# A change to a kernel

A Trainium2 kernel in raw Bass. Each change is traced through the code before it is run; then its result is given, and at the end why.

## The inputs

From the reference program:

~~~python
D_MODEL = 2048
BATCH = 1
SEQ = 256
DEPTH = 2
CHUNK = 64
D_MIX = D_MODEL
N_MIXERS = 4
GROUP_W = D_MIX // N_MIXERS
LRU_HEADS = 4
LRU_BLOCK = GROUP_W // LRU_HEADS
LRU_CONV = 4
LRU_C = 8.0
SCONV_W = 3
GLA_HEADS = 4
GLA_DK = GROUP_W // (2 * GLA_HEADS)
GLA_DV = GROUP_W // GLA_HEADS
GLA_RANK = 16
GLA_TAU = 16.0
ATT_HEADS = 4
ATT_HD = GROUP_W // ATT_HEADS
ATT_PREV_CHUNKS = 8
ATT_BAND = ATT_PREV_CHUNKS + 1
REL_CLIP = 256
N_GROUPS = 4
EXPERTS_PER_GROUP = 4
N_EXPERTS = N_GROUPS * EXPERTS_PER_GROUP
TOP_K = 2
D_EXPERT = D_MODEL // 4
LN_EPS = 1e-5
RMS_EPS = 1e-6
DN_ALPHA = (2 * DEPTH) ** 0.25
DN_BETA = (8 * DEPTH) ** -0.25
IN_SPLITS = (GROUP_W, GROUP_W,
             GROUP_W, GROUP_W, GROUP_W,
             GLA_HEADS * GLA_DK, GLA_HEADS * GLA_DK, GROUP_W, GROUP_W, GLA_RANK,
             GROUP_W, GROUP_W, GROUP_W)
D_IN = sum(IN_SPLITS)
SPLIT_POINTS = tuple(int(p) for p in np.cumsum(IN_SPLITS)[:-1])
~~~

The reference program's inputs, by name, type and shape:

~~~text
x: float32 [1, 256, 2048]
ln0_g: float32 [2048]
ln0_b: float32 [2048]
w_in: float32 [2, 2048, 5648]
conv_a_w: float32 [2, 4, 512]
conv_a_b: float32 [2, 512]
lru_wa: float32 [2, 4, 128, 128]
lru_ba: float32 [2, 512]
lru_wx: float32 [2, 4, 128, 128]
lru_bx: float32 [2, 512]
lru_lam: float32 [2, 512]
conv_b_w: float32 [2, 3, 512]
gla_wa2: float32 [2, 16, 256]
gla_ba2: float32 [2, 256]
gla_norm_w: float32 [2, 512]
att_rel_bias: float32 [2, 4, 513]
w_out: float32 [2, 2048, 2048]
ln1_g: float32 [2, 2048]
ln1_b: float32 [2, 2048]
w_rg: float32 [2, 2048, 4]
b_rg: float32 [2, 4]
w_re: float32 [2, 2048, 16]
b_re: float32 [2, 16]
w_gate: float32 [2, 16, 2048, 512]
w_up: float32 [2, 16, 2048, 512]
w_down: float32 [2, 16, 512, 2048]
ln2_g: float32 [2, 2048]
ln2_b: float32 [2, 2048]
~~~

## The kernel

This version passes the check below. Parts that the changes do not touch are left out, as marked.

~~~python
from contextlib import ExitStack
import numpy as np
import concourse.bass as bass
from concourse import mybir
F32 = mybir.dt.float32
I32 = mybir.dt.int32
U32 = mybir.dt.uint32
ALU = mybir.AluOpType
ACT = mybir.ActivationFunctionType
AX = mybir.AxisListType
P = 128
BLK = 64
KB = 256
SLOTS = 3
HALVES = 2 * SLOTS
BIG = 3.0e38
NEG = -1.0e30
W_IN = [("dq", 4112), ("dk", 4624), ("dv", 5136), ("cqk", 2560), ("cv", 3072), ("cg", 3584),
        ("ax", 0), ("ag", 512), ("bc", 1536), ("bh", 2048), ("bb", 1024)]
C_A = 4096
RANK = 16
ROWS = {"conv_a_w": (0, 16), "conv_a_b": (16, 4), "lru_ba": (20, 4), "lru_bx": (24, 4), "lru_lam": (28, 4),
        "conv_b_w": (32, 12), "gla_ba2": (44, 2), "gla_norm_w": (46, 4)}
NROWS = 50
class Signal:
    def __init__(self, sem, per_layer):
        self.sem, self.per_layer = sem, per_layer
    def at(self, layer, k):
        return layer * self.per_layer + k
def trunk(nc, x, ln0_g, ln0_b, w_in, conv_a_w, conv_a_b, lru_wa, lru_ba, lru_wx, lru_bx, lru_lam, conv_b_w,
          gla_wa2, gla_ba2, gla_norm_w, att_rel_bias, w_out, ln1_g, ln1_b, w_rg, b_rg, w_re, b_re,
          w_gate, w_up, w_down, ln2_g, ln2_b, out):
    _, T, D = x.shape
    L, E = w_gate.shape[0], w_gate.shape[1]
    F = w_gate.shape[3]
    KD = D // P
    KF = F // P
    NT = T // P
    CH = 64
    NC = T // CH
    HEADS = 4
    G = w_rg.shape[2]
    NR = G + E
    S = 2 * T
    SP_ = S + BLK
    N_IN = len(W_IN)
    N_OUT = D // 512
    FIRST_E = N_IN + N_OUT
    PER_SLOT = (FIRST_E + 3 * E) // SLOTS
    assert (FIRST_E + 3 * E) % SLOTS == 0 and FIRST_E % SLOTS == 0 and T == 256 and D == 2048 and F == 512
    ALPHA = float((2 * L) ** 0.25)
    LN_EPS, RMS_EPS = 1e-5, 1e-6
    LRU_C, TAU = 8.0, 16.0
    ctx = ExitStack()
    with ctx:
        def sb(name, shape, dt=F32):
            return ctx.enter_context(nc.sbuf_tensor(name, shape, dt))
        def semaphore(name):
            return ctx.enter_context(nc.semaphore(name))
        def signal(name, per_layer):
            return Signal(semaphore(name), per_layer)
        ring = sb("ring", [P, SLOTS, KD * 512])
        h = sb("h", [P, NT, D])
        arena = sb("arena", [P, 88 * KB])
        def area(kib, words):
            return arena[:, kib * KB:kib * KB + words]
        def unit(kib):
            return area(kib, 1024)
        def blocks(ap, n):
            return ap.rearrange("p (b t) -> p b t", b=n)
        hT = area(0, KD * T).rearrange("p (k t) -> p k t", k=KD)
        mixT = area(16, KD * T).rearrange("p (k t) -> p k t", k=KD)
        a_qT, a_kT, a_v, a_H = unit(32), unit(36), unit(40), unit(44)
        a_P = blocks(area(48, HEADS * 384), HEADS)
        a_PT = blocks(area(54, HEADS * 384), HEADS)
        c_qk, c_v, c_g = unit(60), unit(64), unit(68)
        c_bcum, c_t1 = area(72, 512), area(74, 512)
        c_qd, c_ki, c_ke = area(76, 512), area(78, 512), area(80, 512)
        c_aT = area(82, T)[0:RANK, :]
        c_wa2 = area(83, 256)[0:RANK, :]
        c_wca = area(84, KD * RANK).rearrange("p (k r) -> p k r", k=KD)
        c_keT = area(86, 512).rearrange("p (t c) -> p t c", t=NT)
        c_scT = blocks(unit(32), 8)
        c_state = area(36, 3 * 256).rearrange("p (n b v) -> p n b v", n=3, b=2)
        c_sq, c_rs = unit(44), unit(48)
        r_x, r_g, r_u, r_r, r_i = unit(52), unit(56), unit(60), unit(40), unit(76)
        r_w = area(80, 1024).rearrange("p (m h j) -> p m h j", m=2, h=HEADS)
        r_t = unit(32)
        b_c, b_h, b_cv, b_p = unit(64), unit(68), unit(72), unit(36)
        gb1 = area(72, 2 * D).rearrange("p (m n) -> p m n", m=2)
        xgT = area(0, KD * SP_).rearrange("p (k s) -> p k s", k=KD)
        yT = area(36, KD * SP_).rearrange("p (k s) -> p k s", k=KD)
        ySort = area(0, 4 * D).rearrange("p (b n) -> p b n", b=4)
        hot = area(36, 2 * S).rearrange("p (t s) -> p t s", t=NT)
        hotw = area(40, 2 * S).rearrange("p (t s) -> p t s", t=NT)
        xe = area(72, KD * BLK).rearrange("p (k s) -> p k s", k=KD)
        hmid = area(76, KF * BLK).rearrange("p (f s) -> p f s", f=KF)
        sgate = area(77, KF * BLK).rearrange("p (f s) -> p f s", f=KF)
        pw = area(78, 4 * T).rearrange("p (b t) -> p b t", b=4)
        gb2 = area(56, 2 * D).rearrange("p (m n) -> p m n", m=2)
        par_rows = area(32, P)
        ident, ones, before, anti = sb("ident", [P, P]), sb("ones", [P, P]), sb("before", [P, P]), sb("anti", [P, P])
        causal = sb("causal", [P, P])
        lo_row, hi_row = sb("lo_row", [1, P]), sb("hi_row", [1, P])
        par = sb("par", [P, L, NROWS])
        cs, csn = sb("cs", [P, L, 4]), sb("csn", [P, L, 4])
        cur, cur_cs = sb("cur", [P, NROWS]), sb("cur_cs", [P, 2, 4])
        cur_ln = sb("cur_ln", [P, 2, 2, KD])
        sp = sb("sp", [P, 4, L * 4])
        lnc = sb("lnc", [P, 1 + 2 * L, 2, KD])
        wr = area(52, KD * NR).rearrange("p (k n) -> p k n", k=KD)
        br = area(54, NR)
        desc = sb("desc", [P, 4])
        slot_iota = sb("slot_iota", [P, S], mybir.dt.int16)
# ... lines 115 to 119 left out
        def small(at, shape):
            n = int(np.prod(shape))
            ap = arena[:, 48 * KB + at:48 * KB + at + n]
            if len(shape) == 2:
                return ap.rearrange("p (a b) -> p a b", b=shape[1])
            return ap.rearrange("p (a b c) -> p a b c", b=shape[1], c=shape[2])
# ... lines 126 to 131 left out
        M = small(192, (3, NT, 16))
# ... lines 133 to 137 left out
        ps = ctx.enter_context(nc.psum_tensor("ps", [P, 8, 512], F32))
        def banks(b, n):
            return ps[:, b:b + n, :].rearrange("p b n -> p (b n)")
        def slab(slot):
            return ring[:, slot, :].rearrange("p (k n) -> p k n", k=KD)
        def slab_down(slot):
            return ring[:, slot, :].rearrange("p (k n) -> p k n", k=KF)
        slab_loaded = [[semaphore(f"slab_loaded_{s}{i}") for i in range(2)] for s in range(SLOTS)]
        half_used = semaphore("half_used")
        x_loaded, par_loaded, lnc_loaded = semaphore("x_loaded"), semaphore("par_loaded"), semaphore("lnc_loaded")
# ... lines 148 to 150 left out
        gb0_loaded = semaphore("gb0_loaded")
        gb1_loaded, gb2_loaded = signal("gb1_loaded", 32), signal("gb2_loaded", 32)
        stored = semaphore("stored")
        consts = semaphore("consts")
        par_T, par_ready = semaphore("par_T"), semaphore("par_ready")
        sp_in, sp_exp, cs_ready = semaphore("sp_in"), semaphore("sp_exp"), semaphore("cs_ready")
        var_ready, std_ready, xn_ready = (semaphore(n) for n in ("var_ready", "std_ready", "xn_ready"))
        xnT_done, hT_act, hT_dve = (semaphore(n) for n in ("xnT_done", "hT_act", "hT_dve"))
        h_ready = semaphore("h_ready")
# ... lines 160 to 165 left out
            signal(n, 1) for n in ("ca_done", "ca_evac", "la_done", "la_abs", "la_ln", "bc_ready"))
        exps_ready, qk_ready, bl_ready, dec_ready = (signal(n, 1) for n in ("exps_ready", "qk_ready", "bl_ready", "dec_ready"))
        ke_T, ke_evac, gsc_done, gsc_evac = (signal(n, 1) for n in ("ke_T", "ke_evac", "gsc_done", "gsc_evac"))
        kv_done, state_ready, go_done, sq_ready, ms_done, ms_sqrt, gla_done = (
            signal(n, 1) for n in ("kv_done", "state_ready", "go_done", "sq_ready", "ms_done", "ms_sqrt", "gla_done"))
        u_ready, gates_done, sig_ready, at_ready, om_ready, mult_ready, lru_done, gates_free = (
            signal(n, 1) for n in ("u_ready", "gates_done", "sig_ready", "at_ready", "om_ready", "mult_ready",
                                   "lru_done", "gates_free"))
        mixb_ready = signal("mixb_ready", 2)
        logits_done, ex_in, ex_ready, m_ready, ranks_done, tab_ready, hot_ready = (
            signal(n, 1) for n in ("logits_done", "ex_in", "ex_ready", "m_ready", "ranks_done", "tab_ready", "hot_ready"))
        pwT_done, pw_ready = (signal(n, 1) for n in ("pwT_done", "pw_ready"))
        cur_ready = semaphore("cur_ready")
        gath_done = signal("gath_done", KD)
        gath_act, gath_dve = signal("gath_act", KD // 2), signal("gath_dve", KD // 2)
        xe_ready, gu_done, sg_ready, hm_ready, y_done, y_evac = (
            semaphore(n) for n in ("xe_ready", "gu_done", "sg_ready", "hm_ready", "y_done", "y_evac"))
        yS_done = signal("yS_done", 16)
        yS_act, yS_dve = signal("yS_act", 8), signal("yS_dve", 8)
        sc_done, ffn_add = signal("sc_done", 2 * N_OUT), signal("ffn_add", 2 * N_OUT)
        block = ctx.enter_context(nc.Block())
        def expert_row(eng, row, e):
            hi = {0: S, 1: T // BLK, 2: 4096}[row]
            return eng.value_load(tabi[0:1, row, bass.ds(e, 1)], min_val=1 if row == 1 else 0, max_val=hi)
        def bank_order(head):
            return (head % 2) * 2 + head // 2
        def block_start(first, j):
            return nc.s_assert_within(first + j * BLK, 0, S, skip_runtime_bounds_check_because=
                                      "a block starts at or before its expert's last slot")
        @block.sync
        def _(sp_eng):
            eng = sp_eng
            def load(l, slab_index, slot, halves):
                eng.wait_ge(half_used, l * (2 * (FIRST_E + 3 * E)) + (2 * slab_index + 2))
                for i, (dst, src) in enumerate(halves):
                    eng.dma_start(dst, src()).then_inc(slab_loaded[slot][i], 16)
            eng.dma_start(h[:], x[0].rearrange("(t p) n -> p t n", p=P)).then_inc(x_loaded, 16)
            with eng.Fori(0, L) as l:
                for s, (_, c0) in enumerate(W_IN):
                    src = w_in[bass.ds(l, 1), :, c0:c0 + 512].rearrange("o (p k) n -> p (o k) n", k=KD)
                    eng.wait_ge(half_used, l * (2 * (FIRST_E + 3 * E)) + (2 * s + 2))
                    for i in (1, 0):
                        eng.dma_start(slab(s % SLOTS)[:, 8 * i:8 * i + 8, :], src[:, 8 * i:8 * i + 8, :]
                                      ).then_inc(slab_loaded[s % SLOTS][i], 16)
                for c in range(N_OUT):
                    s = N_IN + c
                    src = w_out[bass.ds(l, 1), :, c * 512:c * 512 + 512].rearrange("o (k p) n -> p (o k) n", p=P)
                    load(l, s, s % SLOTS, [(slab(s % SLOTS)[:, 8 * i:8 * i + 8, :], lambda i=i: src[:, 8 * i:8 * i + 8, :])
                                           for i in range(2)])
                with eng.Fori(0, E) as e:
                    for m, w in enumerate((w_gate, w_up)):
                        src = w.rearrange("l e d f -> (l e) d f")[bass.ds(l * E + e, 1)].rearrange(
                            "o (p k) n -> p (o k) n", k=KD)
                        load(l, FIRST_E + 3 * e + m, m, [(slab(m)[:, 8 * i:8 * i + 8, :], lambda i=i: src[:, 8 * i:8 * i + 8, :])
                                                         for i in range(2)])
                    src = w_down.rearrange("l e f d -> (l e) f d")[bass.ds(l * E + e, 1)].rearrange(
                        "o (k p) n -> p (o k) n", p=P)
                    load(l, FIRST_E + 3 * e + 2, 2, [(slab_down(2)[:, 2 * i:2 * i + 2, :], lambda i=i: src[:, 2 * i:2 * i + 2, :])
                                                     for i in range(2)])
            eng.wait_ge(h_ready, NT * (1 + 2 * L))
            eng.dma_start(out[0].rearrange("(t p) n -> p t n", p=P), h[:]).then_inc(stored, 16)
            eng.wait_ge(stored, 16)
        @block.gpsimd
        def _(eng):
            for t in (ident, before, anti, lo_row, hi_row):
                eng.memset(t[:], 0.0)
            eng.memset(causal[:], 1.0)
            eng.memset(ones[:], 1.0)
            eng.memset(carry[:], 0.0)
            eng.drain()
            eng.memset(lo_row[:, 0:CH], NEG)
            eng.memset(hi_row[:, CH:P], 1.0)
            eng.affine_select(out=ident[:], in_=ident[:], compare_op=ALU.not_equal, fill=1.0, base=0,
                              pattern=[[-1, P]], channel_multiplier=1)
            eng.affine_select(out=anti[:], in_=anti[:], compare_op=ALU.not_equal, fill=1.0, base=-(P - 1),
# ... lines 241 to 245 left out
            eng.iota(slot_iota[:], pattern=[[1, S]], base=0, channel_multiplier=0,
                     allow_small_or_imprecise_dtypes=True)
            eng.iota(desc[:], pattern=[[-1, 4]], base=4, channel_multiplier=0,
                     allow_small_or_imprecise_dtypes=True)
            eng.drain()
            eng.affine_select(out=causal[:, CH:P], in_=causal[:, CH:P], compare_op=ALU.is_ge, fill=0.0, base=-CH,
                              pattern=[[0, CH]], channel_multiplier=1).then_inc(consts, 1)
            def affine_h(gb_loaded, gb_value, gb, read_done, read_value, before_last=()):
                eng.wait_ge(gb_loaded, gb_value)
                eng.wait_ge(read_done, read_value)
                for t in range(NT):
                    eng.tensor_tensor(h[:, t, :], h[:, t, :], gb[:, 0, :], ALU.mult)
                eng.drain()
                for sem, value in before_last:
                    eng.wait_ge(sem, value)
                for t in range(NT):
                    eng.tensor_tensor(h[:, t, :], h[:, t, :], gb[:, 1, :], ALU.add).then_inc(h_ready, 1)
            affine_h(gb0_loaded, 32, gb2, xnT_done, 8)
            with eng.Fori(0, L) as l:
# ... lines 265 to 268 left out
                with eng.Fori(0, E) as e:
                    first, n, g0 = expert_row(eng, 0, e), expert_row(eng, 1, e), expert_row(eng, 2, e)
                    with eng.Fori(0, n) as j:
                        eng.wait_ge(gu_done, g0 + j + 1)
                        eng.tensor_copy(xe, xgT[:, :, bass.ds(block_start(first, j), BLK)]).then_inc(xe_ready, 1)
                affine_h(gb2_loaded.sem, gb2_loaded.at(l, 32), gb2, xnT_done, (2 * l + 3) * 8)
        def norm_T_dyn(eng, l, second):
            eng.wait_ge(var_ready, 2 * l + 2 + second)
            eng.activation(rstd[:, :, 0], rstd[:, :, 1], ACT.Sqrt).then_inc(std_ready, 1)
            for c in range(0, 8, 2):
                eng.wait_ge(xnT_done, (2 * l + 1 + second) * 8 + c + 1)
                for k in (2 * c, 2 * c + 1):
                    last = eng.activation(hT[:, k, :], ps[:, c, (k % 2) * T:(k % 2) * T + T], ACT.Identity,
                                          bias=cur_ln[:, second, 1, k:k + 1],
                                          scale=cur_ln[:, second, 0, k:k + 1])
                last.then_inc(hT_act, 1)
        @block.scalar
        def _(eng):
# ... lines 287 to 302 left out
            for m, v in enumerate((ln0_g, ln0_b)):
                eng.dma_start(gb2[:, m, :], v.rearrange("(o n) -> o n", o=1).to_broadcast([P, D])).then_inc(gb0_loaded, 16)
            eng.drain().then_inc(y_evac, 1)
            eng.wait_ge(sp_in, 1)
            eng.activation(sp[:, 1, :], sp[:, 1, :], ACT.Exp).then_inc(sp_exp, 1)
            def norm_T(n, which, base):
                eng.wait_ge(var_ready, base + 1)
                eng.activation(rstd[:, :, 0], rstd[:, :, 1], ACT.Sqrt).then_inc(std_ready, 1)
                for c in range(0, 8, 2):
                    eng.wait_ge(xnT_done, base * 8 + c + 1)
                    for k in (2 * c, 2 * c + 1):
                        last = eng.activation(hT[:, k, :], ps[:, c, (k % 2) * T:(k % 2) * T + T], ACT.Identity,
                                              bias=lnc[:, which, 1, k:k + 1], scale=lnc[:, which, 0, k:k + 1])
                    last.then_inc(hT_act, 1)
            eng.wait_ge(lnc_loaded, 16 * 2 * (1 + 2 * L))
            norm_T(0, 0, 0)
            with eng.Fori(0, L) as l:
                eng.wait_ge(h_ready, (2 * l + 1) * NT)
                for m in range(1):
                    rb = att_rel_bias[bass.ds(l, 1)]
                    src = bass.AP(tensor=rb.tensor, offset=rb.offset + P + 1,
                                  ap=[[1, P], [att_rel_bias.shape[2], HEADS], [1, T]])
                    eng.dma_start(blocks(a_H, HEADS), src).then_inc(small_loaded.sem, 16)
                eng.dma_start(c_wa2, gla_wa2[bass.ds(l, 1)].rearrange("o r c -> (o r) c")).then_inc(small_loaded.sem, 16)
                eng.dma_start(c_wca, w_in[bass.ds(l, 1), :, C_A:C_A + RANK].rearrange("o (p k) n -> p (o k) n", k=KD)
                              ).then_inc(small_loaded.sem, 16)
                dest = {"dq": a_qT, "dk": a_kT, "dv": a_v, "cqk": c_qk, "cv": c_v, "cg": c_g, "ax": r_x, "ag": r_g,
                        "bc": b_c, "bh": b_h}
                def evacuate(s, func=ACT.Copy, scale=1.0):
                    d = dest[W_IN[s][0]]
                    for i in range(2):
                        eng.wait_ge(acc_full.sem, acc_full.at(l, 2 * s + i + 1))
                        eng.activation(d[:, i * 512:i * 512 + 512], ps[:, i, :], func, scale=scale
                                       ).then_inc(z_evac.sem, 1)
# ... lines 337 to 348 left out
                eng.wait_ge(att_pT.sem, att_pT.at(l, 1))
                eng.activation(a_PT, ps[:, 2:6, 0:384], ACT.Copy).then_inc(att_pTs.sem, 1)
                eng.wait_ge(ca_done.sem, ca_done.at(l, 1))
                eng.activation(c_aT, ps[0:RANK, 6, 0:T], ACT.Copy).then_inc(ca_evac.sem, 1)
                evacuate(5, ACT.Silu)
                eng.wait_ge(att_o.sem, att_o.at(l, 1))
# ... lines 355 to 367 left out
                eng.wait_ge(ke_T.sem, ke_T.at(l, 1))
                eng.activation(c_keT.rearrange("p t c -> p (t c)"), ps[:, 3, :], ACT.Copy).then_inc(ke_evac.sem, 1)
                evacuate(7, ACT.Gelu_apprx_tanh)
                eng.wait_ge(go_done.sem, go_done.at(l, 1))
                eng.activation(c_sq, banks(4, 2), ACT.Square).then_inc(sq_ready.sem, 1)
                for m, w in enumerate((lru_wa, lru_wx)):
                    eng.dma_start(r_w[:, m, :, :], w[bass.ds(l, 1)].rearrange("o h i j -> i (o h) j")
                                  ).then_inc(lru_loaded.sem, 16)
                eng.wait_ge(ms_done.sem, ms_done.at(l, 1))
                eng.activation(c_rs, banks(2, 2), ACT.Identity, bias=RMS_EPS, scale=1.0 / P)
                eng.drain()
                eng.activation(c_rs, c_rs, ACT.Sqrt).then_inc(ms_sqrt.sem, 1)
# ... lines 380 to 382 left out
                eng.wait_ge(gates_done.sem, gates_done.at(l, 1))
                for m, (dst, name) in enumerate(((r_r, "lru_ba"), (r_i, "lru_bx"))):
                    for b in range(4):
                        col = ROWS[name][0] + b
                        last = eng.activation(dst[:, b * T:b * T + T], banks(2 + 4 * m, 2)[:, b * T:b * T + T],
                                              ACT.Sigmoid, bias=cur[:, col:col + 1])
                last.then_inc(gates_free.sem, 1)
# ... lines 390 to 402 left out
                eng.wait_ge(lru_done.sem, lru_done.at(l, 1))
                for m, v in enumerate((ln1_g, ln1_b)):
                    eng.dma_start(gb1[:, m, :], v[bass.ds(l, 1)].to_broadcast([P, D])).then_inc(gb1_loaded.sem, 16)
                eng.dma_start(wr[:, :, 0:G], w_rg[bass.ds(l, 1)].rearrange("o (p k) g -> p (o k) g", k=KD)
                              ).then_inc(router_loaded.sem, 16)
                eng.dma_start(wr[:, :, G:NR], w_re[bass.ds(l, 1)].rearrange("o (p k) g -> p (o k) g", k=KD)
                              ).then_inc(router_loaded.sem, 16)
                eng.dma_start(br[:, 0:G], b_rg[bass.ds(l, 1)].to_broadcast([P, G])).then_inc(router_loaded.sem, 16)
                eng.dma_start(br[:, G:NR], b_re[bass.ds(l, 1)].to_broadcast([P, E])).then_inc(router_loaded.sem, 16)
                norm_T_dyn(eng, l, 0)
                eng.wait_ge(ex_in.sem, ex_in.at(l, 1))
                eng.activation(ex, ex, ACT.Exp).then_inc(ex_ready.sem, 1)
                for k in range(0, KD, 2):
                    eng.wait_ge(gath_done.sem, gath_done.at(l, k + 1))
                    eng.activation(xgT[:, k, 0:S], ps[:, k % 8, :], ACT.Identity,
                                   bias=cur_ln[:, 0, 1, k:k + 1], scale=cur_ln[:, 0, 0, k:k + 1]
                                   ).then_inc(gath_act.sem, 1)
                eng.wait_ge(pwT_done.sem, pwT_done.at(l, 1))
                eng.wait_ge(h_ready, (2 * l + 2) * NT)
                eng.activation(pw.rearrange("p b t -> p (b t)"), banks(6, 2), ACT.Copy).then_inc(pw_ready.sem, 1)
                with eng.Fori(0, E) as e:
                    first, n, g0 = expert_row(eng, 0, e), expert_row(eng, 1, e), expert_row(eng, 2, e)
                    with eng.Fori(0, n) as j:
                        eng.wait_ge(gu_done, g0 + j + 2)
                        eng.activation(sgate.rearrange("p f s -> p (f s)"), ps[:, 0, 0:KF * BLK], ACT.Silu
                                       ).then_inc(sg_ready, 1)
                        eng.wait_ge(y_done, g0 + j + 1)
                        eng.activation(yT[:, :, bass.ds(block_start(first, j), BLK)],
                                       banks(2, 2).rearrange("p (k s) -> p k s", k=KD), ACT.Copy).then_inc(y_evac, 1)
                for c in range(0, 16, 2):
                    eng.wait_ge(yS_done.sem, yS_done.at(l, c + 1))
                    eng.activation(ySort[:, c // 4, (c % 4) * 512:(c % 4) * 512 + 512], ps[:, c % 8, :], ACT.Copy
                                   ).then_inc(yS_act.sem, 1)
                eng.wait_ge(yS_done.sem, yS_done.at(l, 16))
                for m, v in enumerate((ln2_g, ln2_b)):
                    eng.dma_start(gb2[:, m, :], v[bass.ds(l, 1)].to_broadcast([P, D])).then_inc(gb2_loaded.sem, 16)
                norm_T_dyn(eng, l, 1)
        @block.tensor
        def _(eng):
            def turn(n):
                eng.wait_ge(xn_ready, (n + 1) * NT)
                for c in range(8):
                    for k in (2 * c, 2 * c + 1):
                        for t in range(NT):
                            o = (k % 2) * T + t * P
                            last = eng.transpose(ps[:, c, o:o + P], h[:, t, k:D:KD], ident[:])
                    last.then_inc(xnT_done, 1)
            eng.wait_ge(consts, 1)
            eng.wait_ge(par_loaded, 16 * 8 * L)
            eng.transpose(ps[:, 0, 0:L * NROWS], par_rows[0:L * NROWS, :], ident[0:L * NROWS, 0:L * NROWS]
                          ).then_inc(par_T, 1)
            eng.wait_ge(par_ready, 1)
            turn(0)
            eng.drain().then_inc(half_used, HALVES)
            eng.drain().then_inc(gu_done, 1)
            def project(l, s, token_major):
                slot = s % SLOTS
                w = slab(slot)
                n_load = l * PER_SLOT + s // SLOTS + 1
                eng.wait_ge(slab_loaded[slot][0], 16 * n_load)
                eng.wait_ge(slab_loaded[slot][1], 16 * n_load)
                for i in range(2):
                    if s >= 1:
# ... lines 466 to 477 left out
            def release():
                eng.drain().then_inc(half_used, 2)
            with eng.Fori(0, L) as l:
                eng.wait_ge(hT_act, (2 * l + 1) * 4)
# ... lines 482 to 488 left out
                for hd in range(HEADS):
                    for t in range(NT):
                        for sbk in range(t + 1):
                            o = ps[:, 2 + hd, (t + sbk) * P:(t + sbk) * P + P]
                            eng.matmul(o, qT[:, hd, t * P:t * P + P], kT[:, hd, sbk * P:sbk * P + P], start=True, stop=False)
                            last = eng.matmul(o, band[:, hd, (t - sbk) * P:(t - sbk) * P + P], anti[:],
                                              start=False, stop=(sbk < t))
                            if sbk == t:
                                last = eng.matmul(o, lo_row[:], hi_row[:], start=False, stop=True)
# ... lines 498 to 575 left out
                for m in range(2):
                    for b in range(4):
                        last = eng.matmul(banks(2 + 4 * m, 2)[:, b * T:b * T + T], r_w[:, m, b, :],
                                          r_u[:, b * T:b * T + T], start=True, stop=True)
                last.then_inc(gates_done.sem, 1)
                project(l, 9, False)
                release()
                project(l, 10, False)
                release()
                eng.wait_ge(att_done.sem, att_done.at(l, 1))
# ... lines 586 to 588 left out
                for c in range(N_OUT):
                    s = N_IN + c
                    n_load = l * PER_SLOT + s // SLOTS + 1
                    eng.wait_ge(slab_loaded[s % SLOTS][0], 16 * n_load)
                    eng.wait_ge(slab_loaded[s % SLOTS][1], 16 * n_load)
                    for t in range(NT):
                        if c == 0:
                            eng.wait_ge(mixb_ready.sem, mixb_ready.at(l, 2))
                        else:
                            eng.wait_ge(res_add.sem, res_add.at(l, 2 * c - 1 + t))
                        for i, k in enumerate(order):
                            last = eng.matmul(ps[:, t, :], mixT[:, k, t * P:t * P + P], slab(s % SLOTS)[:, k, :],
                                              start=(i == 0), stop=(i == KD - 1))
                        last.then_inc(acc_full.sem, 1)
# ... lines 603 to 612 left out
                eng.wait_ge(m_ready.sem, m_ready.at(l, 1))
                eng.matmul(ps[:, 1, 0:16], before[:], M[:, 2, 0, :], start=True, stop=True)
                eng.matmul(ps[:, 1, 16:32], ones[:], M[:, 2, 0, :], start=True, stop=False)
                eng.matmul(ps[:, 1, 16:32], before[:], M[:, 2, 1, :], start=False, stop=True)
                eng.matmul(ps[:, 1, 32:48], ones[:], M[:, 2, 0, :], start=True, stop=False)
                eng.matmul(ps[:, 1, 32:48], ones[:], M[:, 2, 1, :], start=False, stop=True).then_inc(ranks_done.sem, 1)
                eng.wait_ge(hot_ready.sem, hot_ready.at(l, 1))
                for k in range(KD):
                    if k >= 8:
                        if k % 2 == 0:
                            eng.wait_ge(gath_act.sem, gath_act.at(l, (k - 8) // 2 + 1))
                        else:
                            eng.wait_ge(gath_dve.sem, gath_dve.at(l, (k - 8) // 2 + 1))
                    for t in range(NT):
                        last = eng.matmul(ps[:, k % 8, :], h[:, t, k:D:KD], hot[:, t, :], start=(t == 0), stop=(t == NT - 1))
                    last.then_inc(gath_done.sem, 1)
                eng.wait_ge(gath_act.sem, gath_act.at(l, 8))
                eng.wait_ge(gath_dve.sem, gath_dve.at(l, 8))
                for sbk in range(4):
                    for t in range(NT):
                        last = eng.transpose(banks(6, 2)[:, sbk * T + t * P:sbk * T + t * P + P],
                                             hotw[:, t, sbk * P:sbk * P + P], ident[:])
                last.then_inc(pwT_done.sem, 1)
                def expert_block(g, last_block):
                    eng.wait_ge(xe_ready, g + 1)
                    for m in range(2):
                        for f in range(KF):
                            for k in range(KD):
                                last = eng.matmul(ps[:, 0, (m * KF + f) * BLK:(m * KF + f + 1) * BLK],
                                                  slab(m)[:, k, f * P:f * P + P], xe[:, k, :],
                                                  start=(k == 0), stop=(k == KD - 1))
                        if m == 1:
                            last.then_inc(gu_done, 1)
                        if last_block:
                            release()
                    eng.wait_ge(hm_ready, g + 1)
                    eng.wait_ge(y_evac, g + 1)
                    for d in range(KD):
                        for f in range(KF):
                            last = eng.matmul(banks(2, 2)[:, d * BLK:d * BLK + BLK], slab_down(2)[:, f, d * P:d * P + P],
                                              hmid[:, f, :], start=(f == 0), stop=(f == KF - 1))
                    last.then_inc(y_done, 1)
                    if last_block:
                        release()
                with eng.Fori(0, E) as e:
                    n, g0 = expert_row(eng, 1, e), expert_row(eng, 2, e)
                    for slot in range(SLOTS):
                        for i in range(2):
                            eng.wait_ge(slab_loaded[slot][i], 16 * (l * PER_SLOT + FIRST_E // SLOTS + e + 1))
                    with eng.If(n > 1):
                        with eng.Fori(0, n - 1) as j:
                            expert_block(g0 + j, False)
                    expert_block(g0 + n - 1, True)
                n, g0 = expert_row(eng, 1, E - 1), expert_row(eng, 2, E - 1)
                eng.wait_ge(y_evac, g0 + n + 1)
                for c in range(16):
                    if c >= 8:
                        if c % 2 == 0:
                            eng.wait_ge(yS_act.sem, yS_act.at(l, (c - 8) // 2 + 1))
                        else:
                            eng.wait_ge(yS_dve.sem, yS_dve.at(l, (c - 8) // 2 + 1))
                    for q in range(4):
                        last = eng.transpose(ps[:, c % 8, q * P:q * P + P],
                                             yT[:, (c % 4) * 4 + q, (c // 4) * P:(c // 4) * P + P], ident[:])
                    last.then_inc(yS_done.sem, 1)
                eng.wait_ge(yS_act.sem, yS_act.at(l, 8))
                eng.wait_ge(yS_dve.sem, yS_dve.at(l, 8))
                eng.wait_ge(pw_ready.sem, pw_ready.at(l, 1))
# ... lines 681 to 688 left out
        def _(eng):
            def tt(o, a, b, op):
                return eng.tensor_tensor(o, a, b, op)
            def ts(o, a, s1, s2, op0, op1=None):
                return eng.tensor_scalar(o, a, s1, s2, op0, op1) if op1 is not None else eng.tensor_scalar(o, a, s1, None, op0)
# ... lines 694 to 713 left out
            def column(l, name, i):
                return cur[:, ROWS[name][0] + i:ROWS[name][0] + i + 1]
# ... lines 716 to 719 left out
            s0, s1, s2, s3 = (sp[:, i, :].rearrange("p (l b) -> p l b", l=L) for i in range(4))
            ts(s0, lam, -1.0, 0.0, ALU.mult, ALU.max)
            eng.scalar_tensor_tensor(s1, lam, -1.0, lam, ALU.mult, ALU.min).then_inc(sp_in, 1)
            eng.wait_ge(sp_exp, 1)
# ... lines 724 to 747 left out
            with eng.Fori(0, L) as l:
# ... lines 749 to 751 left out
                eng.tensor_copy(cur_cs[:, 1, :], csn[:, bass.ds(l, 1), :].rearrange("p o r -> p (o r)"))
                eng.tensor_copy(cur_ln[:], lnc[:, bass.ds(2 * l + 1, 2), :, :]).then_inc(cur_ready, 1)
                eng.wait_ge(att_scores.sem, att_scores.at(l, 1))
                eng.tensor_reduce(nmax[:, 0, :], ps[:, 2:6, 0:P], AX.X, ALU.max, negate=True)
                eng.tensor_reduce(nmax[:, 1, :], ps[:, 2:6, P:384], AX.X, ALU.max, negate=True).then_inc(att_max.sem, 1)
                eng.wait_ge(att_exp.sem, att_exp.at(l, 1))
                eng.reciprocal(rsum[:], rsum[:])
# ... lines 759 to 869 left out
                eng.drain()
                def first_of(dst, vals, top):
                    eng.tensor_reduce(top, vals, AX.X, ALU.max)
                    eng.drain()
                    tt(rk, vals, top.to_broadcast([P, NT, 4]), ALU.is_equal)
                    eng.drain()
                    tt(rk, rk, desc[:].rearrange("p (o n) -> p o n", o=1).to_broadcast([P, NT, 4]), ALU.mult)
                    eng.drain()
                    eng.tensor_reduce(rkm, rk, AX.X, ALU.max)
                    eng.drain()
                    tt(dst, rk, rkm.to_broadcast([P, NT, 4]), ALU.is_equal)
                    eng.drain()
# ... lines 882 to 910 left out
                eng.drain()
                ts(tab[:, 1, :], tab[:, 0, :], float(BLK), 1.0, ALU.is_gt, ALU.add)
                for lim in range(2 * BLK, T, BLK):
                    eng.drain()
                    eng.scalar_tensor_tensor(tab[:, 1, :], tab[:, 0, :], float(lim), tab[:, 1, :], ALU.is_gt, ALU.add)
# ... lines 916 to 940 left out
                eng.memset(xgT[:, :, S:SP_], 0.0)
                ht = area(46, 512)
                for t in range(NT):
                    ts(hotw[:, t, :], slot_iota[:], pos12[:, 0, t, :], wts[:, 0, t, :], ALU.is_equal, ALU.mult)
                    ts(ht, slot_iota[:], pos12[:, 1, t, :], wts[:, 1, t, :], ALU.is_equal, ALU.mult)
                    eng.drain()
                    tt(hotw[:, t, :], hotw[:, t, :], ht, ALU.add)
                    eng.drain()
                for k in range(1, KD, 2):
                    eng.wait_ge(gath_done.sem, gath_done.at(l, k + 1))
                    ts(xgT[:, k, 0:S], ps[:, k % 8, :], cur_ln[:, 0, 0, k:k + 1],
                       cur_ln[:, 0, 1, k:k + 1], ALU.mult, ALU.add).then_inc(gath_dve.sem, 1)
                with eng.Fori(0, E) as e:
                    n, g0 = expert_row(eng, 1, e), expert_row(eng, 2, e)
                    with eng.Fori(0, n) as j:
                        eng.wait_ge(sg_ready, g0 + j + 1)
                        tt(hmid.rearrange("p f s -> p (f s)"), sgate.rearrange("p f s -> p (f s)"),
                           ps[:, 0, KF * BLK:2 * KF * BLK], ALU.mult).then_inc(hm_ready, 1)
                for c in range(1, 16, 2):
                    eng.wait_ge(yS_done.sem, yS_done.at(l, c + 1))
                    eng.tensor_copy(ySort[:, c // 4, (c % 4) * 512:(c % 4) * 512 + 512], ps[:, c % 8, :]
                                    ).then_inc(yS_dve.sem, 1)
                eng.wait_ge(h_ready, (2 * l + 2) * NT)
                for c in range(N_OUT):
                    for t in range(NT):
                        eng.wait_ge(sc_done.sem, sc_done.at(l, 2 * c + t + 1))
                        sl = h[:, t, c * 512:c * 512 + 512]
                        eng.scalar_tensor_tensor(sl, sl, ALPHA, ps[:, 2 * c + t, :], ALU.mult, ALU.add)
                eng.drain()
                norm(2 * l + 2, cur_ln[:, 1])
                eng.drain()
_INS = ['x', 'ln0_g', 'ln0_b', 'w_in', 'conv_a_w', 'conv_a_b', 'lru_wa', 'lru_ba', 'lru_wx', 'lru_bx', 'lru_lam',
        'conv_b_w', 'gla_wa2', 'gla_ba2', 'gla_norm_w', 'att_rel_bias', 'w_out', 'ln1_g', 'ln1_b', 'w_rg', 'b_rg',
        'w_re', 'b_re', 'w_gate', 'w_up', 'w_down', 'ln2_g', 'ln2_b']
def kernel(**inputs):
    import numpy as _np
    import concourse.bacc as _bacc
    from concourse import mybir as _mybir
    from concourse.bass_utils import run_bass_kernel_spmd as _run
    nc = _bacc.Bacc("TRN2", target_bir_lowering=False, num_devices=1)
    arrays, args = {}, []
    for name in _INS:
        a = _np.ascontiguousarray(inputs[name])
        arrays[f"in_{name}_dram"] = a
        args.append(nc.dram_tensor(f"in_{name}_dram", a.shape, _mybir.dt.from_np(a.dtype), kind="ExternalInput").ap())
    args.append(nc.dram_tensor("out_0_dram", inputs["x"].shape, _mybir.dt.float32, kind="ExternalOutput").ap())
# ... lines 987 to 990 left out
~~~

## The check

Each version is built for the chip and then run in the instruction-level simulator with its race detector on. The run must end, and the outputs must be finite and agree with the reference within bounds. A version can fail by a data race, a semaphore race, a deadlock, NaN or inf, wrong values, a read of memory that it has not written, or a refusal by the build. The simulator fills memory that was never written with NaN and refuses most reads of bytes that still belong to an earlier tile.

## Change 1, to the kernel above

~~~diff
--- before.py
+++ after.py
@@ -94,8 +94,9 @@
         hot = area(36, 2 * S).rearrange("p (t s) -> p t s", t=NT)
         hotw = area(40, 2 * S).rearrange("p (t s) -> p t s", t=NT)
         xe = area(72, KD * BLK).rearrange("p (k s) -> p k s", k=KD)
-        hmid = area(76, KF * BLK).rearrange("p (f s) -> p f s", f=KF)
-        sgate = area(77, KF * BLK).rearrange("p (f s) -> p f s", f=KF)
+        hmid, sgate = area(76, 256), area(77, 256)
+        hmT = area(82, 2 * P).rearrange("p (q n) -> p q n", q=2)
+        yraw = area(83, 1024)
         pw = area(78, 4 * T).rearrange("p (b t) -> p b t", b=4)
         gb2 = area(56, 2 * D).rearrange("p (m n) -> p m n", m=2)
         par_rows = area(32, P)
@@ -178,8 +179,9 @@
         cur_ready = semaphore("cur_ready")
         gath_done = signal("gath_done", KD)
         gath_act, gath_dve = signal("gath_act", KD // 2), signal("gath_dve", KD // 2)
-        xe_ready, gu_done, sg_ready, hm_ready, y_done, y_evac = (
-            semaphore(n) for n in ("xe_ready", "gu_done", "sg_ready", "hm_ready", "y_done", "y_evac"))
+        xe_ready, gu_done, sg_ready, hm_ready, hmT_done, hmT_ready, y_done, yraw_ready, yt_done, y_evac = (
+            semaphore(n) for n in ("xe_ready", "gu_done", "sg_ready", "hm_ready", "hmT_done", "hmT_ready", "y_done",
+                                   "yraw_ready", "yt_done", "y_evac"))
         yS_done = signal("yS_done", 16)
         yS_act, yS_dve = signal("yS_act", 8), signal("yS_dve", 8)
         sc_done, ffn_add = signal("sc_done", 2 * N_OUT), signal("ffn_add", 2 * N_OUT)
@@ -203,7 +205,7 @@
             with eng.Fori(0, L) as l:
                 for s, (_, c0) in enumerate(W_IN):
                     src = w_in[bass.ds(l, 1), :, c0:c0 + 512].rearrange("o (p k) n -> p (o k) n", k=KD)
-                    eng.wait_ge(half_used, l * (2 * (FIRST_E + 3 * E)) + (2 * s + 2))
+                    eng.wait_ge(half_used, l * (2 * (FIRST_E + 3 * E)) + max(2 * s + 2, 4))
                     for i in (1, 0):
                         eng.dma_start(slab(s % SLOTS)[:, 8 * i:8 * i + 8, :], src[:, 8 * i:8 * i + 8, :]
                                       ).then_inc(slab_loaded[s % SLOTS][i], 16)
@@ -213,11 +215,13 @@
                     load(l, s, s % SLOTS, [(slab(s % SLOTS)[:, 8 * i:8 * i + 8, :], lambda i=i: src[:, 8 * i:8 * i + 8, :])
                                            for i in range(2)])
                 with eng.Fori(0, E) as e:
-                    for m, w in enumerate((w_gate, w_up)):
-                        src = w.rearrange("l e d f -> (l e) d f")[bass.ds(l * E + e, 1)].rearrange(
-                            "o (p k) n -> p (o k) n", k=KD)
-                        load(l, FIRST_E + 3 * e + m, m, [(slab(m)[:, 8 * i:8 * i + 8, :], lambda i=i: src[:, 8 * i:8 * i + 8, :])
-                                                         for i in range(2)])
+                    eng.wait_ge(half_used, l * (2 * (FIRST_E + 3 * E)) + 2 * (FIRST_E + 3 * e + 1) + 2)
+                    for i in range(2):
+                        for m, w in enumerate((w_gate, w_up)):
+                            src = w.rearrange("l e d f -> (l e) d f")[bass.ds(l * E + e, 1)].rearrange(
+                                "o (p k) n -> p (o k) n", k=KD)
+                            eng.dma_start(slab(m)[:, 8 * i:8 * i + 8, :], src[:, 8 * i:8 * i + 8, :]
+                                          ).then_inc(slab_loaded[m][i], 16)
                     src = w_down.rearrange("l e f d -> (l e) f d")[bass.ds(l * E + e, 1)].rearrange(
                         "o (k p) n -> p (o k) n", p=P)
                     load(l, FIRST_E + 3 * e + 2, 2, [(slab_down(2)[:, 2 * i:2 * i + 2, :], lambda i=i: src[:, 2 * i:2 * i + 2, :])
@@ -424,11 +428,18 @@
                     first, n, g0 = expert_row(eng, 0, e), expert_row(eng, 1, e), expert_row(eng, 2, e)
                     with eng.Fori(0, n) as j:
                         eng.wait_ge(gu_done, g0 + j + 2)
-                        eng.activation(sgate.rearrange("p f s -> p (f s)"), ps[:, 0, 0:KF * BLK], ACT.Silu
-                                       ).then_inc(sg_ready, 1)
+                        eng.activation(sgate, ps[:, 0, 0:256], ACT.Silu).then_inc(sg_ready, 1)
+                        eng.wait_ge(hmT_done, g0 + j + 1)
+                        eng.activation(hmT.rearrange("p q n -> p (q n)"), ps[:, 1, 0:256], ACT.Copy
+                                       ).then_inc(hmT_ready, 1)
                         eng.wait_ge(y_done, g0 + j + 1)
-                        eng.activation(yT[:, :, bass.ds(block_start(first, j), BLK)],
-                                       banks(2, 2).rearrange("p (k s) -> p k s", k=KD), ACT.Copy).then_inc(y_evac, 1)
+                        eng.activation(yraw, banks(2, 2), ACT.Copy).then_inc(yraw_ready, 1)
+                        eng.wait_ge(yt_done, g0 + j + 1)
+                        dst = yT.rearrange("p (i c q) s -> p c i q s", i=2, c=2)
+                        src = banks(4, 2).rearrange("p (i q c s) -> p c i q s", i=2, q=4, c=2)
+                        for c in range(2):
+                            last = eng.activation(dst[:, c, :, :, bass.ds(block_start(first, j), BLK)], src[:, c], ACT.Copy)
+                        last.then_inc(y_evac, 1)
                 for c in range(0, 16, 2):
                     eng.wait_ge(yS_done.sem, yS_done.at(l, c + 1))
                     eng.activation(ySort[:, c // 4, (c % 4) * 512:(c % 4) * 512 + 512], ps[:, c % 8, :], ACT.Copy
@@ -633,36 +644,48 @@
                         last = eng.transpose(banks(6, 2)[:, sbk * T + t * P:sbk * T + t * P + P],
                                              hotw[:, t, sbk * P:sbk * P + P], ident[:])
                 last.then_inc(pwT_done.sem, 1)
-                def expert_block(g, last_block):
+                def expert_block(g, e, last_block):
+                    n_load = l * PER_SLOT + FIRST_E // SLOTS + e + 1
                     eng.wait_ge(xe_ready, g + 1)
-                    for m in range(2):
-                        for f in range(KF):
-                            for k in range(KD):
-                                last = eng.matmul(ps[:, 0, (m * KF + f) * BLK:(m * KF + f + 1) * BLK],
-                                                  slab(m)[:, k, f * P:f * P + P], xe[:, k, :],
+                    for i in range(2):
+                        eng.wait_ge(slab_loaded[0][i], 16 * n_load)
+                        eng.wait_ge(slab_loaded[1][i], 16 * n_load)
+                        for k in range(8 * i, 8 * i + 8):
+                            for c in range(2):
+                                last = eng.matmul(ps[64 * c:64 * c + BLK, 0, :], xe[:, k, :],
+                                                  ring[:, 0:2, k * 512 + c * 256:k * 512 + c * 256 + 256],
                                                   start=(k == 0), stop=(k == KD - 1))
-                        if m == 1:
+                        if i == 1:
                             last.then_inc(gu_done, 1)
                         if last_block:
                             release()
                     eng.wait_ge(hm_ready, g + 1)
-                    eng.wait_ge(y_evac, g + 1)
-                    for d in range(KD):
-                        for f in range(KF):
-                            last = eng.matmul(banks(2, 2)[:, d * BLK:d * BLK + BLK], slab_down(2)[:, f, d * P:d * P + P],
-                                              hmid[:, f, :], start=(f == 0), stop=(f == KF - 1))
+                    for q in range(2):
+                        last = eng.transpose(ps[:, 1, q * P:q * P + P], hmid[:, q * P:q * P + P], ident[:])
+                    last.then_inc(hmT_done, 1)
+                    eng.wait_ge(hmT_ready, g + 1)
+                    for f in range(KF):
+                        if f % 2 == 0:
+                            eng.wait_ge(slab_loaded[2][f // 2], 16 * n_load)
+                        for ch in range(4):
+                            r0 = 64 * (ch % 2)
+                            last = eng.matmul(ps[r0:r0 + BLK, 2 + ch // 2, :], hmT[:, f % 2, 64 * (f // 2):64 * (f // 2) + BLK],
+                                              slab_down(2)[:, f, ch * 512:ch * 512 + 512],
+                                              start=(f == 0), stop=(f == KF - 1))
                     last.then_inc(y_done, 1)
                     if last_block:
                         release()
+                    eng.wait_ge(yraw_ready, g + 1)
+                    eng.wait_ge(y_evac, g + 1)
+                    for q in range(8):
+                        last = eng.transpose(banks(4, 2)[:, q * P:q * P + P], yraw[:, q * P:q * P + P], ident[:])
+                    last.then_inc(yt_done, 1)
                 with eng.Fori(0, E) as e:
                     n, g0 = expert_row(eng, 1, e), expert_row(eng, 2, e)
-                    for slot in range(SLOTS):
-                        for i in range(2):
-                            eng.wait_ge(slab_loaded[slot][i], 16 * (l * PER_SLOT + FIRST_E // SLOTS + e + 1))
                     with eng.If(n > 1):
                         with eng.Fori(0, n - 1) as j:
-                            expert_block(g0 + j, False)
-                    expert_block(g0 + n - 1, True)
+                            expert_block(g0 + j, e, False)
+                    expert_block(g0 + n - 1, e, True)
                 n, g0 = expert_row(eng, 1, E - 1), expert_row(eng, 2, E - 1)
                 eng.wait_ge(y_evac, g0 + n + 1)
                 for c in range(16):
@@ -954,8 +977,7 @@
                     n, g0 = expert_row(eng, 1, e), expert_row(eng, 2, e)
                     with eng.Fori(0, n) as j:
                         eng.wait_ge(sg_ready, g0 + j + 1)
-                        tt(hmid.rearrange("p f s -> p (f s)"), sgate.rearrange("p f s -> p (f s)"),
-                           ps[:, 0, KF * BLK:2 * KF * BLK], ALU.mult).then_inc(hm_ready, 1)
+                        tt(hmid, sgate, ps[:, 0, 256:512], ALU.mult).then_inc(hm_ready, 1)
                 for c in range(1, 16, 2):
                     eng.wait_ge(yS_done.sem, yS_done.at(l, c + 1))
                     eng.tensor_copy(ySort[:, c // 4, (c % 4) * 512:(c % 4) * 512 + 512], ps[:, c % 8, :]
~~~

### Trace

1. Hunks in order.
 - Views: `hmid`, `sgate` become flat [128,256] at KiB 76 and 77. New `hmT` is at 82 (256 words) and `yraw` at 83 (1024 words).
 - Semaphores: `hmT_done`, `hmT_ready`, `yraw_ready`, `yt_done` are added.
 - `w_in` loads: the wait on `half_used` becomes `max(2 * s + 2, 4)`.
 - Expert loads: one wait, then gate and up interleaved by half.
 - Scalar: silu on bank 0, copy bank 1 to `hmT`, banks 2-3 to `yraw`, banks 4-5 to `yT`.
 - Tensor: `expert_block` has swapped operands, two transpose stages and slab waits moved inside.
 - Vector: flat multiply into `hmid`.

2. Space. `xgT` is 16*576 = 9216 words, KiB 0-36; `yT` 36-72; `xe` 72-76; `hmid` 76-77; `sgate` 77-78; `pw` 78-82; `hmT` 82-83; `yraw` 83-87. The arena ends at 88. Nothing overlaps among these.

3. Do `hmT` and `yraw` hit `gb1` (72-88) while GpSimd still reads it? Scalar passes `eng.wait_ge(h_ready, (2 * l + 2) * NT)` before the `pw` copy, and `h_ready` rises on the additions that read `gb[:, 1, :]`, after the multiplies and a drain. Scalar writes both new buffers later in its own stream. In the next layer `c_wca` (84-88) is loaded by a scalar DMA; the last PE read of `yraw` is covered by scalar's wait on `yt_done`. Closed.

4. `half_used`. It starts at 6, and each release adds 2. In the last block the first release now means that the first halves of slots 0 and 1 are free, and the second that both slabs are free. Expert e waits for 2*(15+3e+1)+2 = 34+6e, so 14+3e releases. Release index 13+3e is the `i == 1` release of expert e-1. For e=0 it is slab 13, already past slab 12 in slot 0. Correct.

5. Layer wrap. For l=1, s=0 the target is 126+4 = 130, so 62 releases: indices 60 and 61 are the two gate/up releases of expert 15. Without the `max`, 128 would be met with half of slot 0 still to be read. s=1 also needs 130; s=2 needs 132, which is release 63, after the down matmuls. At l=0 the value 6 exceeds 4. Closed by `max(2 * s + 2, 4)`.

6. `slab_loaded`. `n_load` = 21l+5+e+1, as before. Each semaphore gets one +16 per load, and its next load waits for a release that follows PE's wait on it. Slot 2: f=0 waits half 0, f=2 waits half 1, matching `slab_down(2)[:, 2 * i:2 * i + 2, :]`. In non-last blocks nothing is released, and the last block repeats the waits at once. No increment can stand in for another.

7. Gate/up matmul. Stationary `xe[:, k, :]` is [128,64]; moving `ring[:, 0:2, k*512+c*256 ...]` is [128,2,256], 512 columns; output is 64 partitions by 512 words, one bank. Slots are ordered gate, up, so columns 0-255 are gate and 256-511 up. Row p*16+k matches xe's k layout. Is the shared bank a problem for `start=(k == 0)`? c=0 covers partitions 0-63 and c=1 64-127. The Trainium skill's PSUM page clears has_written per bank and written 32-partition quadrant, so the groups are independent. Start partition 64 is an allowed column tile. The output is 2-D against a 3-D moving pattern; the element counts agree, while the builder's shape test is not printed.

8. Transposing `hmid`. Partition 64c+s, column q*128+p holds F = 256c+128q+p. After the transpose, `hmT[p, q, 64c+s]` holds it. Down uses f: row f*128+p, so c=f//2 and q=f%2, exactly `hmT[:, f % 2, 64 * (f // 2):...]`. First f=0: q 0, columns 0-63; f=2: q 0, columns 64-127; f=3: q 1, columns 64-127.

9. Down output. ch=0 goes to bank 2 partitions 0-63, ch=1 to bank 2 64-127, ch=2 and 3 to bank 3. These are four groups in four separate bank-half areas, so interleaving starts over f clears no neighbour's bits. The moving slice is 512 wide inside n=2048. All 128 partitions of both banks are written before `yraw` copies them.

10. Rearrangement into `yT`. Transpose q=4i+qq leaves column i*512+qq*128+c*64+s with D tile (2i+c)*4+qq = 8i+4c+qq. The source split "(i q c s)" and destination split "(i c q)" give the same index. Middle case i=1, c=0, qq=2: source column 768, destination k=10; original feature (2*1)*512+2*128 = 1280 = 10*128. Correct. Each activation has partition plus three free dims. The destination ends at most at 512+64 = 576.

11. Reuse across blocks g-1 and g.
 - Bank 0: PE waited `hm_ready` g, and the vector read follows scalar's read through `sg_ready`.
 - `xe`: GpSimd waits `gu_done` g+1, raised by the final c=1, k=15 matmul; the skill's TensorE page says matmuls complete in program order.
 - `sgate`: vector's read is covered through `hm_ready`, then `hmT_done`.
 - `hmid`: scalar waited `hmT_done` g before raising `sg_ready` g+1, so vector cannot overwrite early.
 - Bank 1: PE waited `hmT_ready` g. `hmT`: scalar waited `y_done` g.
 - Banks 2-3: PE waited `yraw_ready` g. `yraw`: scalar waited `yt_done` g.
 - Banks 4-5: `eng.wait_ge(y_evac, g + 1)`; the initial drain gives 1, so g=0 passes and g needs block g-1's evacuation.

12. Bank conflicts. Scalar can read banks 4-5 of block g-1 while PE writes 0, 1, 2 and 3 of block g. PE touches 4-5 only after `y_evac`. On entry, all eight gather banks are drained by the waits on `gath_act` and `gath_dve` 8; banks 6-7 are not touched by the experts.

13. `y_evac` sits on the second of two activations. ScalarE is strict FIFO, and `norm_T` groups its increments alike. After the loop PE waits `g0 + n + 1`, so every `yT` write is in before the sorting transposes.

14. Deadlock. PE: gu, then hmT_done, y_done, yt_done. Scalar: sg, hmT_ready, yraw_ready, y_evac. Vector sits between sg and hm. Each wait is raised by a step that does not need a later one; first trip g=0: gu_done 2, sg 1, hm 1, hmT 1, y 1, yraw 1, y_evac already 1, yt 1. All new counters rise once per block, like `hm_ready`. Sync's slot 2 load needs only the previous down release.

15. Operands. Vector multiply reads one PSUM and one SBUF tensor; GpSimd touches no PSUM; PSUM is fp32 throughout. Stale data: `hmT`, `yraw` and `hmid` are fully written before being read.

16. Weighing. No fault was found. The riskiest place is the half-release protocol at the layer wrap, closed by `max(2 * s + 2, 4)`; next is banks 4-5, closed by the `y_evac` wait. What remains is the builder's view of the strided moving operand and the left-out scratch views. The forecast is a pass.

Verdict before the run: it passes the check (chance of passing: 89 in 100).

### Result

The version passed the check.

## Why change 1 passed

A near version failed with a data race:

~~~text
RaceCondition: Single-core race (core 0)
WRITE(ring) without proper synchronization with prior op WRITE(ring) that updates slab_loaded_01 to 336, but this WRITE only waited on slab_loaded_01 >= 320. Both are SDMA packets (numbered per (queue, engine) ring, over the whole run, in the order their producers registered them): prior is packets on HWDGE queue of SP (qSPDynamicHW) engines 0,1,2,3,4,5,6,7,8,9,10,11,12,13,14,15 (#123 on engine 0); current is packets on HWDGE queue of SP (qSPDynamicHW) engines 0,1,2,3,4,5,6,7,8,9,10,11,12,13,14,15 (#127 on engine 0): same ring (engine 0), but no packet from #123 up to (not including) #127 carr [cut]
[cut]
~~~

From that version to this one:

~~~diff
--- before.py
+++ after.py
@@ -206,5 +206,5 @@
                 for s, (_, c0) in enumerate(W_IN):
                     src = w_in[bass.ds(l, 1), :, c0:c0 + 512].rearrange("o (p k) n -> p (o k) n", k=KD)
-                    eng.wait_ge(half_used, l * (2 * (FIRST_E + 3 * E)) + (2 * s + 2))
+                    eng.wait_ge(half_used, l * (2 * (FIRST_E + 3 * E)) + max(2 * s + 2, 4))
                     for i in (1, 0):
                         eng.dma_start(slab(s % SLOTS)[:, 8 * i:8 * i + 8, :], src[:, 8 * i:8 * i + 8, :]
~~~

The layer wrap could most easily have broken. In `expert_block` the first release of a last block now follows only the `i == 0` matmuls, so it frees half of slots 0 and 1, not a slab. `half_used` starts at 6. In layer 1 the near version's `s = 0` wait was 126 + 2 = 128, which is 61 releases. The 61st is expert 15's first release, made before the tensor engine waits on half 1. With `for i in (1, 0)`, half 1 is loaded first.

The message fits. `slab_loaded_01` is slot 0, half 1. `PER_SLOT` is 21, so layer 0's last load raises it to 16 * 21 = 336. Sync knew only of 320, the load before. The current write is therefore likely layer 1's first `w_in` load, landing on expert 15's gate load. `max(2 * s + 2, 4)` makes the wait 130, or 62 releases. The 62nd comes after the waits for 336 and the `i == 1` matmuls.

The deciding rule is from the message: a write to the ring needs a wait that covers the prior write's increment. The Trainium skill agrees that two DMAs on one queue are not ordered, and that the full completion count is what shows the data has landed.

On a chip. No chip run of this version is shown, and a pass in the simulator leaves that open.

The trace in hindsight. The forecast was right. Step 5 decided it: "128 would be met with half of slot 0 still to be read" is the near version's fault. Step 3 is false at "`c_wca` (84-88)": `KD * RANK` is 256 words, so KiB 84 to 85, and the `yt_done` argument still covers it. Step 12 is false at "while PE writes 0, 1, 2 and 3 of block g": scalar evacuates banks 4-5 before its next silu, and `hm_ready` needs that silu, so only bank 0 can be written then. Step 3 also leaned on the left-out layer call for `gb1`. The result settles, for the build, step 7's doubt about the 3-D moving operand, and, for this run, step 16's about left-out scratch views.

To carry over. When a release signal is changed to stand for half of two slabs instead of one whole slab, recompute every wait on that counter, including the first load after the loop wraps, and check that it covers the consumer's wait on the previous load of the same half.
